# Hybrid block: modulated norms, pooling, gated delta mixing and SiLU feed-forward

A Trainium2 kernel in raw Bass, and a series of changes to it. Each change is traced through the code, then its result is given.

The kernel runs one block over 1024 tokens of width 1024, with one instruction stream per engine and named semaphores ordering the streams. Weights are loaded into rotating slots and split into a high and a low part for the projections; the pool branch is projected into PSUM banks 4 to 7, normalised per token and kept in `ypool`. The delta mixer then walks eight chunks of 128 tokens: each `body` interleaves the preparation of chunk `cc`, whose triangular inverse is built in seven levels in `Tm`, `Um` and `Xm`, with the recurrence, output projection and residual of chunk `cc - 1`. Loops handle two chunks per trip, so wait counts are expressions of the loop variable, and `Chain` counts an engine's waits on its own results. A feed-forward over 22 tiles and a final norm close the block.

## The inputs

The reference program's inputs, by name, type and shape:

~~~text
x: float32 [1, 1024, 1024]
c: float32 [1, 1024]
w_ada: float32 [1, 1024, 6144]
b_ada: float32 [1, 6144]
norm_mix_gain: float32 [1, 1024]
w_in: float32 [1, 1024, 3340]
conv_w: float32 [1, 4, 2304]
a_log: float32 [1, 6]
dt_bias: float32 [1, 6]
gdn_norm_gain: float32 [1, 128]
w_pool: float32 [1, 4, 64, 64]
pool_scale: float32 [1, 256]
w_out: float32 [1, 1024, 1024]
norm_ffn_gain: float32 [1, 1024]
w_gate_up: float32 [1, 1024, 5632]
w_down: float32 [1, 2816, 1024]
norm_final_gain: float32 [1024]
~~~

## The kernel

This version passes the check below. Parts that the changes do not touch are left out, as marked.

~~~python
import concourse.bass as bass
from concourse import mybir
from concourse.alu_op_type import AluOpType as ALU
from contextlib import ExitStack
F32 = mybir.dt.float32
F32R = mybir.dt.float32r
BF16 = mybir.dt.bfloat16
I16 = mybir.dt.int16
ACT = mybir.ActivationFunctionType
AX = mybir.AxisListType
P = 128
D_MODEL, SEQ = 1024, 1024
KT = D_MODEL // P
NC = SEQ // P
POOL_W, HEADS, HD = 256, 6, 128
GDN_W = HEADS * HD
CONV = 4
D_FF = 2816
FT = D_FF // P
IN_COLS = POOL_W + 4 * GDN_W + 2 * HEADS
EPS = 1e-6
PT = POOL_W // P
QKVT = 3 * GDN_W // P
ZT = GDN_W // P
G3 = 3
GW = G3 * P
HALF = 512
LEVELS = 7
PAD = 16
SMALL_A = 3 * KT + 6 * KT
CA_C, CA_GM, CA_GF, CA_B = 0, KT, 2 * KT, 3 * KT
CB_CONV, CB_PS, CB_GG = 0, CONV * QKVT, CONV * QKVT + PT
SMALL_B = CB_GG + 1
WINDOWS = (2, 4, 8, 16)
BA_COL = IN_COLS - P
BA_ROW = P - 2 * HEADS - 96
KB = 1024
SBUF_BASE, SBUF_END = 16512, 212832
def settled(eng, value):
    return value if isinstance(value, int) else eng.compute_val(value)
class Chain:
    def __init__(self, eng, sem):
        self.eng, self.sem, self.n, self.dyn, self.n0 = eng, sem, 0, 0, 0
    def link(self, ins):
        self.n += 1
        ins.then_inc(self.sem, 1)
        self.eng.wait_ge(self.sem, self.n + self.dyn)
    def enter(self, trip, per):
        self.n0, self.dyn = self.n, trip * per
    def leave(self, trips, per):
        assert self.n - self.n0 == per, (self.n - self.n0, per)
        self.n, self.dyn = self.n0 + trips * per, 0
def hybrid_block(nc, x, c, w_ada, b_ada, norm_mix_gain, w_in, conv_w, a_log, dt_bias, gdn_gain,
# ... lines 54 to 57 left out
    def at(name, off, free, dt=F32):
        return nc.alloc_sbuf_tensor_at(name, [P] + list(free), dt, offset=SBUF_BASE + off)
    off = [0]
    def small(name, free, dt=F32):
        n = 2 if dt == BF16 else 4
        for f in free:
            n *= f
        t = at(name, off[0], free, dt)
        off[0] += (n + 31) // 32 * 32
        assert off[0] <= 8 * KB + 512, off
        return t
# ... lines 69 to 83 left out
    NSC = 5
    S_BETA, S_G, S_EG, S_ED, S_EL = range(NSC)
# ... lines 86 to 110 left out
    WS = 4
# ... lines 112 to 116 left out
    SW = PAD + SEQ
# ... lines 118 to 136 left out
    def temp(name, free=(HEADS, P), dt=F32, alias=None):
        n = 4 * free[0] * free[1]
        o = pos[0] if alias is None else alias
        t = at(name, o, list(free), dt)
        if alias is None:
            pos[0] += n
        return t, o
# ... lines 144 to 149 left out
    NA, _ = temp("NA")
    Um = [temp(f"Um{s}")[0] for s in range(2)]
    QD = [temp(f"QD{s}")[0] for s in range(2)]
# ... lines 153 to 171 left out
    DS = 4
# ... lines 173 to 182 left out
    with ctx:
        ps = ctx.enter_context(nc.psum_tensor("ps", [P, 8, HALF], F32))
        def sem(name):
            return ctx.enter_context(nc.semaphore(name))
        def bank2(b):
            return ps[:, b:b + 2, :].rearrange("p a n -> p (a n)")
        def grp(b):
            return ps[:, b, 0:GW]
        def grp3(b):
            return ps[:, b, 0:GW].rearrange("p (h n) -> p h n", h=G3)
        def bc(t, g):
            return t[:, G3 * g:G3 * g + G3].unsqueeze(2).to_broadcast([P, G3, P])
        def flat(t, g=None):
            v = t[:, :, :] if g is None else t[:, G3 * g:G3 * g + G3, :]
            return v.rearrange("p h n -> p (h n)")
# ... lines 198 to 253 left out
                "decay_ready", "inverse_init", "kk_products", "qk_products", "na_ready", "qd_ready",
                "level_product", "inverse_updated", "inverse_transposed", "u_ready",
                "level_x_product", "level_x_ready")]
        (s_s, s_ks, s_o1, s_r, s_o1c, s_vmm, s_v, s_o2, s_sd, s_o, s_sso, s_on, s_otr, s_yf,
         s_yhi, s_ylo, s_op, s_h2, s_ssx2, s_rst2, s_xn2, s_htr, s_h2n) = [
            sem(n) for n in (
                "state_ready", "k_state_product", "q_state_product", "rhs_ready", "o1_copied",
                "v_new_product", "v_new_ready", "o2_product", "state_delta", "o_ready",
                "o_square_sums", "o_normalised", "o_transposed", "y_ready", "y_hi_ready",
                "y_lo_ready", "mix_product", "h2_ready", "h2_square_sum", "h2_rstd",
                "h2_normalised", "h2_transposed", "h2_transpose_evacuated")]
        s_wosp = sem("w_out_split")
        s_u_ld = [sem(f"gate_up_loaded{s}") for s in range(WS)]
        s_uhi = sem("gate_up_hi")
        s_ulo = sem("gate_up_lo")
        s_f_hf = sem("ffn_modulated")
        s_f_hi = sem("ffn_hi_ready")
        s_f_lo = sem("ffn_lo_ready")
        s_gu = sem("gate_up_product")
        s_sil = sem("gate_activated")
        s_hid = sem("hidden_ready")
        s_d_ld = [sem(f"down_loaded{s}") for s in range(DS)]
        s_dhi = sem("down_hi")
        s_dlo = sem("down_lo")
        s_down = sem("down_step_done")
# ... lines 279 to 287 left out
        def w_cols(t):
            return t * P if t < PT else (BA_COL if t == PT else (t - 1) * P)
        NT = PT + 1 + QKVT + ZT
# ... lines 291 to 293 left out
        def _(sp):
# ... lines 295 to 304 left out
            for t in range(NC):
                sp.dma_start(x_sl[t][:, :], x2[t * P:(t + 1) * P, :]).then_inc(s_xs[t], 16)
            sp.dma_start(al_b[:, :], a_log.to_broadcast([P, HEADS])).then_inc(s_x, 16)
            sp.dma_start(dt_b[:, :], dt_bias.to_broadcast([P, HEADS])).then_inc(s_x, 16)
            sp.dma_start(gate_m[:, :], b_ada[:, 2 * D_MODEL:3 * D_MODEL].to_broadcast(
                [P, D_MODEL])).then_inc(s_x, 16)
# ... lines 311 to 341 left out
            def stage_load(cc, s):
                sp.dma_start(stage[s][:, :, :],
                             spill3[:, :, bass.ds(cc * P, P)]).then_inc(s_stg[s], 16)
            def x_load(cc):
                sp.dma_start(xt[:, :, :].rearrange("p k n -> p (k n)"),
                             x2[bass.ds(cc * P, P), :]).then_inc(s_xin, 16)
            def h2_store(cc):
                sp.wait_ge(s_h2, cc + 1)
                sp.dma_start(h2_d[bass.ds(cc * P, P), :],
                             xt[:, :, :].rearrange("p k n -> p (k n)")).then_inc(s_h2st, 16)
            stage_load(0, 0)
            sp.dma_start(wo_raw[:, :, :],
                         wout.rearrange("(k p) n -> p k n", p=P)).then_inc(s_wo, 16)
            stage_load(1, 1)
            x_load(0)
            def step(cc, s):
                sp.wait_ge(s_yf, cc * 2)
                if s is not None:
                    stage_load(cc + 1, s)
                h2_store(cc - 1)
                sp.wait_ge(s_h2st, cc * 16)
                sp.wait_ge(s_xn2, cc)
                x_load(cc)
# ... lines 365 to 369 left out
            def gu_load(f, s, up):
                sp.dma_start(u_raw[s][:, :, :], wgu[:, bass.ds(f * P + up * D_FF, P)].rearrange(
                    "(k p) n -> p k n", p=P)).then_inc(s_u_ld[s], 16)
# ... lines 373 to 381 left out
            def d_load(k, s):
                sp.dma_start(d_raw[s][:, :], wdn[bass.ds(k * P, P), :]).then_inc(s_d_ld[s], 16)
# ... lines 384 to 398 left out
            def second_pass(first, end):
                with sp.Fori(first, end) as i:
                    for j in range(4):
                        sp.wait_ge(s_down, i * 4 + (j + 19))
                        d_load(i * 4 + j, (j + 22) % 4)
            def store(t):
                sp.wait_ge(s_fin, t + 1)
                sp.dma_start(out2[t * P:(t + 1) * P, :], fin[t % 4][:, :]).then_inc(s_out, 16)
# ... lines 407 to 419 left out
        def _(pool):
# ... lines 421 to 446 left out
                    w = WINDOWS[2 * t + hf]
                    rows = slice(64 * hf, 64 * hf + 64)
                    for j in range(w - 1):
                        g.memset(rcnt[rows, t, j:j + 1], 1.0 / (j + 1))
                    ch.link(g.memset(rcnt[rows, t, w - 1:PAD], 1.0 / w))
            g.memset(seqb[0][:, 0:PAD], 0.0)
            g.memset(seqb[1][:, 0:PAD], 0.0).then_inc(s_const, 1)
            for t in range(NC):
                pool.wait_ge(s_ss, t + 1)
                g.tensor_tensor(rst[:, t:t + 1], ssx[:, t:t + 1], mhalf[:, 0:1],
                                ALU.pow).then_inc(s_rst, 1)
            def split(s, count):
                count = settled(pool, count)
                pool.wait_ge(s_const, 1)
                pool.wait_ge(s_w[s], count)
                ch.link(g.tensor_copy(w_hi[s][:, :, :], w_raw[s][:, :, :]))
                g.tensor_tensor(w_lo[s][:, :, :], w_raw[s][:, :, :],
                                w_hi[s][:, :, :].bitcast(F32), ALU.subtract).then_inc(s_wsplit, 1)
            for t in range(T0):
                split(t, 16)
            with pool.Fori(0, 6) as i:
                ch.enter(i, 4)
                for j in range(4):
                    split((3 + j) % 4, i * 16 + (16 if j == 0 else 32))
            ch.leave(6, 4)
            for h in range(2):
                pool.wait_ge(s_pst, h + 1)
                g.tensor_tensor(acc[1][:, h * HALF:(h + 1) * HALF],
                                acc[0][:, h * HALF:(h + 1) * HALF],
                                mhalf[:, 0:1].to_broadcast([P, HALF]),
                                ALU.pow).then_inc(s_psq, 1)
            pool.wait_ge(s_scr, 1)
            def p_part(cc, s, first):
                pool.wait_ge(s_ssr, cc + 1)
                g.tensor_tensor(rr[s][:, :], ssb[:, :], mhalf[:, :], ALU.pow).then_inc(s_rr, 1)
                for gr in range(2):
                    g.tensor_tensor(slg[:, G3 * gr:G3 * gr + G3, :],
                                    below[:, :].unsqueeze(1).to_broadcast([P, G3, P]),
                                    bc(sc[s][:, S_G, :], gr), ALU.mult).then_inc(s_slg, 1)
                for gr in range(2):
                    count = settled(pool, cc * 2 + (gr + 1))
                    pool.wait_ge(s_const, 1)
                    pool.wait_ge(s_arg, count)
                    g.tensor_copy(Tm[:, G3 * gr:G3 * gr + G3, :],
                                  ident[:, :].unsqueeze(1).to_broadcast([P, G3, P])
                                  ).then_inc(s_ti, 1)
                for gr in range(2):
                    e = Em[:, G3 * gr:G3 * gr + G3, :]
                    pool.wait_ge(s_exp, cc * 2 + (gr + 1))
                    ch.link(g.tensor_tensor(e, e, tri[:, :].unsqueeze(1).to_broadcast(
                        [P, G3, P]), ALU.mult))
                    g.tensor_tensor(e, e, bc(rr[s][:, HEADS:], gr), ALU.mult).then_inc(s_e, 1)
            def r_part(cc, s):
                pool.wait_ge(s_sso, cc * 2 + 2)
                ch.link(g.tensor_tensor(oc[:, 0, :], sso[:, :], rq2[s][:, :], ALU.mult))
                ch.link(g.tensor_tensor(oc[:, 1, :], oc[:, 0, :], epsh[:, :], ALU.add))
                ch.link(g.tensor_tensor(oc[:, 2, :], oc[:, 1, :], mhalf[:, 0:HEADS], ALU.pow))
                ch.link(g.tensor_tensor(oc[:, 3, :], oc[:, 2, :], rr[s][:, 0:HEADS], ALU.mult))
                for gr in range(2):
                    o = om[:, G3 * gr:G3 * gr + G3, :]
                    g.tensor_tensor(o, o, bc(oc[:, 3, :], gr), ALU.mult).then_inc(s_on, 1)
            def r_tail(cc):
                pool.wait_ge(s_ssx2, cc + 1)
                g.tensor_tensor(rst2[:, 0:1], ssx2[:, 1:2], mhalf[:, 0:1],
                                ALU.pow).then_inc(s_rst2, 1)
            def body(cc, s):
                p_part(cc, s, False)
                r_part(cc - 1, 1 - s)
                r_tail(cc - 1)
            p_part(0, 0, True)
            pool.wait_ge(s_wo, 16)
            for k in range(KT):
                ch.link(g.tensor_copy(wo_hi[:, k, :], wo_raw[:, k, :]))
                g.tensor_tensor(wo_lo[:, k, :], wo_raw[:, k, :], wo_hi[:, k, :].bitcast(F32),
                                ALU.subtract).then_inc(s_wosp, 1)
            PER = 2 * (2 + 4)
            with pool.Fori(0, 3) as i:
                ch.enter(i, PER)
                body(i * 2 + 1, 1)
                body(i * 2 + 2, 0)
            ch.leave(3, PER)
            body(7, 1)
            r_part(7, 1)
            r_tail(7)
            for t in range(NC):
                pool.wait_ge(s_fss, t + 1)
                g.tensor_tensor(ssf[:, NC + t:NC + t + 1], ssf[:, t:t + 1], mhalf[:, 0:1],
                                ALU.pow).then_inc(s_frs, 1)
        @block.scalar
        def _(act):
# ... lines 537 to 547 left out
            for t in range(NC):
                act.wait_ge(s_xtr, t + 1)
                a.activation(hn_f[:, :, t * P:(t + 1) * P],
                             bank2(2 * (t % 2)).rearrange("p (k n) -> p k n", k=KT),
                             ACT.Copy).then_inc(s_xev, 1)
            for k in range(KT):
                act.wait_ge(s_hf, k + 1)
                a.activation(hn_hi[:, k, :], hn_f[:, k, :], ACT.Copy).then_inc(s_hhi, 1)
            def evac(t, slot, used):
                act.wait_ge(s_proj, t + 1)
                if used is not None:
                    act.wait_ge(*used)
                a.activation(seqb[slot][:, PAD:], bank2(2 * slot), ACT.Copy).then_inc(s_evac, 1)
            evac(0, 0, None)
            evac(1, 1, None)
            act.wait_ge(s_proj, 3)
            act.wait_ge(s_seq, 1)
            a.activation(seqb[0][0:32, PAD:], bank2(0)[96:128, :], ACT.Copy).then_inc(s_evac, 1)
            def ada_load(k):
                for s in range(2):
                    act.wait_ge(s_ada_used, k * 2 + (KT - 1 + s))
                    act.dma_start(ada_w[s][:, :],
                                  wada[bass.ds(k * P, P), (2 + 2 * s) * D_MODEL:
                                       (4 + 2 * s) * D_MODEL]).then_inc(s_ada[s], 16)
            def spill(n, slot):
                act.dma_start(qkvz_d[bass.ds(n, 1), :, :].rearrange("a p n -> p (a n)"),
                              act_o[slot][:, :]).then_inc(s_spill[slot], 16)
# ... lines 575 to 598 left out
            with act.Fori(0, 3) as i:
                for j in range(2):
# ... lines 601 to 607 left out
                    spill(n, 1 - slot)
            act.wait_ge(s_pmm, 1)
            act.wait_ge(s_conv, QKVT)
            for t in range(PT):
                ch.link(a.activation(ypool[:, t, :], bank2(4 + 2 * t), ACT.Copy))
                a.activation(seqb[t][:, PAD:], ypool[:, t, :], ACT.Square).then_inc(s_pss, 1)
            act.wait_ge(s_sp, 1)
            a.activation(spt[:, 0, :, :], spt[:, 0, :, :], ACT.Exp, scale=-1.0).then_inc(s_spa, 1)
# ... lines 616 to 629 left out
            def squares(cc, s, dma):
                act.wait_ge(s_stg[s], dma)
                if cc is not None:
                    act.wait_ge(s_u, cc * (2 * LEVELS))
                a.activation(flat(sqb), stage[s][:, 0:2 * HEADS, :].rearrange(
                    "p h n -> p (h n)"), ACT.Square).then_inc(s_sq, 1)
            def p_kbT(cc, s):
                for gr in range(2):
                    act.wait_ge(s_kbtr, cc * 2 + (gr + 1))
                    a.activation(flat(KbT[s], gr), grp(2 * gr), ACT.Copy).then_inc(s_kbT, 1)
            def p_exp(cc, guard):
                for gr in range(2):
                    act.wait_ge(s_arg, cc * 2 + (gr + 1))
                    if guard:
                        act.wait_ge(s_qd, cc * 2)
                    a.activation(flat(Em, gr), grp(2 * gr + 1), ACT.Exp).then_inc(s_exp, 1)
            def level_u(cc, s, lv):
                for gr in range(2):
                    act.wait_ge(s_utr, cc * (2 * LEVELS) + (2 * lv + gr + 1))
                    a.activation(flat(Um[s], gr), grp(2 * gr), ACT.Copy).then_inc(s_u, 1)
            def level_x(cc, lv):
                for gr in range(2):
                    act.wait_ge(s_xmm, cc * (2 * LEVELS - 2) + (2 * (lv - 1) + gr + 1))
                    a.activation(flat(Xm, gr), grp(2 * gr), ACT.Copy).then_inc(s_xc, 1)
            def r_o1(cc, guard):
                for gr in range(2):
                    act.wait_ge(s_o1, cc * 2 + (gr + 1))
                    if guard:
                        act.wait_ge(s_ylo, cc * 2)
                    a.activation(flat(om, gr), grp(5 + 2 * gr), ACT.Copy).then_inc(s_o1c, 1)
            def r_v(cc):
                for gr in range(2):
                    act.wait_ge(s_vmm, cc * 2 + (gr + 1))
                    a.activation(flat(Rm, gr), grp(4 + 2 * gr), ACT.Copy).then_inc(s_v, 1)
            def r_sso(cc):
                for gr in range(2):
                    act.wait_ge(s_o, cc * 2 + (gr + 1))
                    for h in range(G3 * gr, G3 * gr + G3):
                        last = a.activation(junk2[:, h, :], om[:, h, :], ACT.Square,
                                            accum_out=sso[:, h:h + 1])
                    last.then_inc(s_sso, 1)
            def r_yhi(cc):
                a.activation(y_hi[:, 0:PT, :], ypool[:, :, bass.ds(cc * P, P)],
                             ACT.Copy).then_inc(s_yhi, 1)
                for gr in range(2):
                    act.wait_ge(s_yf, cc * 2 + (gr + 1))
                    a.activation(y_hi[:, PT + G3 * gr:PT + G3 * gr + G3, :],
                                 om[:, G3 * gr:G3 * gr + G3, :], ACT.Copy).then_inc(s_yhi, 1)
            def r_ssx(cc):
                act.wait_ge(s_h2, cc + 1)
                a.activation(flat(junk2), flat(xt), ACT.Square,
                             accum_out=ssx2[:, 0:1]).then_inc(s_h2sq, 1)
            def r_h2n(cc):
                for h in range(2):
                    act.wait_ge(s_htr, cc * 2 + (h + 1))
                    a.activation(h2n_f[:, 4 * h:4 * h + 4, bass.ds(cc * P, P)],
                                 ps[:, 4 + 2 * h, :].rearrange("p (k n) -> p k n", k=4),
                                 ACT.Copy).then_inc(s_h2n, 1)
            def body(cc, s, dma):
                squares(cc, s, dma)
                r_o1(cc - 1, True if not isinstance(cc, int) or cc > 1 else True)
                p_kbT(cc, s)
                p_exp(cc, True)
                r_v(cc - 1)
                level_u(cc, s, 0)
                r_sso(cc - 1)
                for lv in range(1, LEVELS):
                    level_x(cc, lv)
                    level_u(cc, s, lv)
                    if lv == 2:
                        r_yhi(cc - 1)
                r_ssx(cc - 1)
                r_h2n(cc - 1)
            squares(None, 0, 16)
            p_kbT(0, 0)
            p_exp(0, False)
            level_u(0, 0, 0)
            for lv in range(1, LEVELS):
                level_x(0, lv)
                level_u(0, 0, lv)
            with act.Fori(0, 3) as i:
                body(i * 2 + 1, 1, i * 16 + 16)
                body(i * 2 + 2, 0, i * 16 + 32)
            body(7, 1, 64)
            r_o1(7, True)
            r_v(7)
            r_sso(7)
            r_yhi(7)
            r_ssx(7)
            r_h2n(7)
            def f_hi(k):
                act.wait_ge(s_f_hf, k + 1)
                a.activation(h2n_hi[:, k, :], h2n_f[:, k, :], ACT.Copy).then_inc(s_f_hi, 1)
            def u_hi_copy(s, dma):
                act.wait_ge(s_u_ld[s], dma)
                a.activation(u_hi[s][:, :, :], u_raw[s][:, :, :], ACT.Copy).then_inc(s_uhi, 1)
            u_hi_copy(0, 16)
            u_hi_copy(1, 16)
# ... lines 728 to 731 left out
            def silu(f, guard):
                act.wait_ge(s_gu, f + 1)
                if guard:
                    act.wait_ge(s_hid, f)
                a.activation(silu_t[:, :], bank2(silu.b), ACT.Silu).then_inc(s_sil, 1)
            silu.b = 0
            act.wait_ge(s_h2, NC)
# ... lines 739 to 758 left out
            def d_hi_copy(k, h, s, dma, used):
                act.wait_ge(s_d_ld[s], dma)
                if used is not None:
                    act.wait_ge(s_down, used)
                a.activation(d_hi[s][:, :], d_raw[s][:, :], ACT.Copy)
                a.activation(a_hi[s][:, :], hid[:, bass.ds(k, 1), h * HALF:(h + 1) * HALF].rearrange(
                    "p a n -> p (a n)"), ACT.Copy).then_inc(s_dhi, 1)
            act.wait_ge(s_hid, FT)
            act.wait_ge(s_gu, FT)
# ... lines 768 to 774 left out
            def out_sq(t):
                act.wait_ge(s_fh, t + 1)
                a.activation(fjunk[:, :], h_re[t % 4][:, :], ACT.Square,
                             accum_out=ssf[:, t:t + 1]).then_inc(s_fsq, 1)
            for n in range(24, 28):
                d_hi_copy(n - FT, 1, n % 4, 16 * (n // 4 + 1), n - 3)
# ... lines 781 to 791 left out
        def _(dve):
# ... lines 793 to 816 left out
            def modulation(mc, gc, base, gain, waitv):
                dve.wait_ge(s_ada_mm, waitv)
                ch.link(v.tensor_tensor(mc[:, :], ps[:, 7, 0:2 * KT],
                                        cols_a[:, CA_B + base:CA_B + base + 2 * KT], ALU.add))
                ch.link(v.scalar_tensor_tensor(out=gc[:, :], in0=mc[:, KT:2 * KT], scalar=1.0,
                                               in1=cols_a[:, gain:gain + KT], op0=ALU.add,
                                               op1=ALU.mult))
# ... lines 824 to 891 left out
            def ada_rest(k, first):
                ccol = cols_a[:, bass.ds(k + CA_C, 1)]
                for s in range(2):
# ... lines 895 to 899 left out
                    else:
                        dve.wait_ge(s_ada_used, k * 2 + (KT - 1 + s))
                        v.scalar_tensor_tensor(out=dst, in0=ada_w[s][:, :], scalar=ccol, in1=dst,
                                               op0=ALU.mult, op1=ALU.add).then_inc(s_ada_used, 1)
            for n in range(2):
                conv.guard = None
# ... lines 906 to 919 left out
            for gt, gate in enumerate((gate_m, gate_f)):
                dve.wait_ge(s_gmm, gt + 1)
                v.tensor_tensor(gate[:, :], gate[:, :], bank2(4), ALU.add).then_inc(s_gev, 1)
            aa = ba[:, :, HEADS:2 * HEADS]
            ch.link(v.tensor_tensor(spt[:, 1, :, :], aa,
# ... lines 925 to 930 left out
                                    ALU.add))
            ch.link(v.reciprocal(allsc[:, :, S_BETA, :], allsc[:, :, S_BETA, :]))
            v.tensor_scalar(spt[:, 0, :, :], spt[:, 0, :, :], 1.0, None, ALU.add).then_inc(s_sp, 1)
            ch.link(v.tensor_scalar(spt[:, 1, :, :], spt[:, 1, :, :], 0.0, None, ALU.max))
            dve.wait_ge(s_spa, 4)
            ch.link(v.tensor_tensor(spt[:, 2, :, :], spt[:, 1, :, :], spt[:, 0, :, :], ALU.add))
            ch.link(v.tensor_tensor(spt[:, 1, :, :], spt[:, 2, :, :],
                                    al_b[:, :].unsqueeze(1).to_broadcast([P, NC, HEADS]),
                                    ALU.mult))
            ch.link(v.tensor_scalar(spt[:, 0, :, :], spt[:, 1, :, :], -1.0, None, ALU.mult))
            v.tensor_copy(allsc[:, :, S_G, :], spt[:, 0, :, :]).then_inc(s_sp, 1)
            dve.wait_ge(s_pmm, 2)
            for h in range(2):
                v.tensor_scalar(acc[0][:, h * HALF:(h + 1) * HALF], ps[:, 4 + h, :],
                                1.0 / POOL_W, EPS, ALU.mult, ALU.add).then_inc(s_pst, 1)
            dve.wait_ge(s_psq, 2)
            for t in range(PT):
                last = v.scalar_tensor_tensor(out=ypool[:, t, :], in0=ypool[:, t, :],
                                              scalar=cols_b[:, CB_PS + t:CB_PS + t + 1],
                                              in1=acc[1][:, 0:SEQ], op0=ALU.mult, op1=ALU.mult)
                last.then_inc(s_prs, 1)
            dve.wait_ge(s_ex, 1)
            v.memset(Sm[:, :, :], 0.0).then_inc(s_scr, 1)
            def p_head(cc, s):
                dve.wait_ge(s_vtr, cc * 2 + 2)
                ch.link(v.tensor_copy(sc[s][:, :, :], allsc[:, bass.ds(cc, 1), :, :].rearrange(
                    "p a b h -> p (a b) h")))
                v.tensor_scalar(ssb[:, :], ps[:, 3, GW:GW + 2 * HEADS], EPS, None,
                                ALU.add).then_inc(s_ssr, 1)
                for gr in range(2):
                    v.tensor_tensor(Vb[s][:, G3 * gr:G3 * gr + G3, :], grp3(2 * gr + 1),
                                    bc(sc[s][:, S_BETA, :], gr), ALU.mult).then_inc(s_vb, 1)
            def p_k(cc, s):
                dve.wait_ge(s_rr, cc + 1)
                rk = rr[s][:, HEADS:2 * HEADS]
                rq = rr[s][:, 0:HEADS]
                v.scalar_tensor_tensor(out=nbk[:, :], in0=rk, scalar=-1.0,
                                       in1=sc[s][:, S_BETA, :], op0=ALU.mult, op1=ALU.mult)
                v.scalar_tensor_tensor(out=rq2[s][:, :], in0=rq,
                                       scalar=1.0 / HD, in1=rq, op0=ALU.mult, op1=ALU.mult)
                ch.link(v.tensor_tensor(kdec[:, :], rk, sc[s][:, S_ED, :], ALU.mult))
                for gr in range(2):
                    v.tensor_tensor(kb[:, G3 * gr:G3 * gr + G3, :], grp3(2 * gr), bc(nbk, gr),
                                    ALU.mult)
                    v.tensor_tensor(Kd[s][:, G3 * gr:G3 * gr + G3, :], grp3(2 * gr),
                                    bc(kdec, gr), ALU.mult).then_inc(s_kdd, 1)
            def p_na(cc, s):
                for gr in range(2):
                    dve.wait_ge(s_kk, cc * 2 + (gr + 1))
                    dve.wait_ge(s_e, cc * 2 + (gr + 1))
                    v.tensor_tensor(flat(NA, gr), grp(2 * gr), flat(Em, gr),
                                    ALU.mult).then_inc(s_na, 1)
                for gr in range(2):
                    dve.wait_ge(s_qk, cc * 2 + (gr + 1))
                    v.tensor_tensor(flat(QD[s], gr), grp(2 * gr + 1), flat(Em, gr),
                                    ALU.mult).then_inc(s_qd, 1)
            def level_t(cc, lv):
                for gr in range(2):
                    count = settled(dve, cc * (2 * LEVELS) + (2 * lv + gr + 1))
                    dve.wait_ge(s_const, 2)
                    dve.wait_ge(s_y, count)
                    if lv == 0:
                        dve.wait_ge(s_ti, cc * 2 + (gr + 1))
                    v.copy_predicated(Tm[:, G3 * gr:G3 * gr + G3, :],
                                      lmask[:, lv, :].bitcast(I16).unsqueeze(1).to_broadcast(
                                          [P, G3, P]), grp3(2 * gr + 1)).then_inc(s_t, 1)
            def r_rhs(cc, s):
                for gr in range(2):
                    dve.wait_ge(s_ks, cc * 2 + (gr + 1))
                    for n in range(G3):
                        h = G3 * gr + n
                        last = v.scalar_tensor_tensor(
                            out=Rm[:, h, :], in0=ps[:, 4 + 2 * gr, n * P:(n + 1) * P],
# ... lines 1004 to 1023 left out
            def r_y(cc, s):
# ... lines 1025 to 1034 left out
                for gr in range(2):
                    dve.wait_ge(s_yhi, cc * 3 + (gr + 2))
                    r = slice(PT + G3 * gr, PT + G3 * gr + G3)
                    v.tensor_tensor(y_lo[:, r, :], om[:, G3 * gr:G3 * gr + G3, :],
                                    y_hi[:, r, :].bitcast(F32), ALU.subtract).then_inc(s_ylo, 1)
            def r_h2(cc):
                dve.wait_ge(s_op, cc + 1)
                x_ = flat(xt)
                t_ = flat(xn2)
                v.tensor_tensor(t_[:, 0:HALF], ps[:, 4, :], gate_m[:, 0:HALF], ALU.mult)
                ch.link(v.tensor_tensor(t_[:, HALF:], ps[:, 6, :], gate_m[:, HALF:], ALU.mult))
                dve.wait_ge(s_xin, cc * 16 + 16)
                v.tensor_tensor(x_, x_, t_, ALU.add).then_inc(s_h2, 1)
            def r_xn(cc):
                dve.wait_ge(s_h2sq, cc + 1)
                v.tensor_scalar(ssx2[:, 1:2], ssx2[:, 0:1], 1.0 / D_MODEL, EPS, ALU.mult,
                                ALU.add).then_inc(s_ssx2, 1)
                dve.wait_ge(s_rst2, cc + 1)
                v.tensor_scalar(flat(xn2), flat(xt), rst2[:, 0:1], None,
                                ALU.mult).then_inc(s_xn2, 1)
            def body(cc, s):
                p_head(cc, s)
                r_rhs(cc - 1, 1 - s)
                p_k(cc, s)
                p_na(cc, s)
                r_state(cc - 1, 1 - s)
                level_t(cc, 0)
                level_t(cc, 1)
                level_t(cc, 2)
                r_y(cc - 1, 1 - s)
                for lv in range(3, 7):
                    level_t(cc, lv)
                r_h2(cc - 1)
                r_xn(cc - 1)
            p_head(0, 0)
            p_k(0, 0)
            p_na(0, 0)
            for lv in range(LEVELS):
                level_t(0, lv)
            PER = 2 * 3
            with dve.Fori(0, 3) as i:
                ch.enter(i, PER)
                body(i * 2 + 1, 1)
                body(i * 2 + 2, 0)
            ch.leave(3, PER)
            body(7, 1)
            r_rhs(7, 1)
            r_state(7, 1)
            r_y(7, 1)
            r_h2(7)
            r_xn(7)
            def u_lo_sub(s, n):
                dve.wait_ge(s_uhi, n)
                v.tensor_tensor(u_lo[s][:, :, :], u_raw[s][:, :, :],
                                u_hi[s][:, :, :].bitcast(F32), ALU.subtract).then_inc(s_ulo, 1)
            u_lo_sub(0, 1)
            u_lo_sub(1, 2)
# ... lines 1092 to 1095 left out
            def hidden(f, b):
                dve.wait_ge(s_sil, f + 1)
                v.tensor_tensor(hid[:, bass.ds(f, 1), :].rearrange("p a n -> p (a n)"),
                                silu_t[:, :], bank2(b + 2), ALU.mult).then_inc(s_hid, 1)
            with dve.Fori(0, FT // 2 - 1) as i:
                hidden(i * 2, 0)
# ... lines 1102 to 1108 left out
            def d_lo_sub(k, h, s, n):
                dve.wait_ge(s_dhi, n)
                v.tensor_tensor(d_lo[s][:, :], d_raw[s][:, :], d_hi[s][:, :].bitcast(F32),
                                ALU.subtract)
                v.tensor_tensor(a_lo[s][:, :],
                                hid[:, bass.ds(k, 1), h * HALF:(h + 1) * HALF].rearrange(
                                    "p a n -> p (a n)"), a_hi[s][:, :].bitcast(F32),
                                ALU.subtract).then_inc(s_dlo, 1)
            with dve.Fori(0, 5) as i:
                for j in range(4):
# ... lines 1119 to 1122 left out
            def residual(t):
# ... lines 1124 to 1133 left out
                v.tensor_tensor(h_re[t % 4][:, :], h_re[t % 4][:, :], fin[t % 4][:, :],
                                ALU.add).then_inc(s_fh, 1)
            def finish(t):
                dve.wait_ge(s_fsq, t + 1)
                v.tensor_scalar(ssf[:, t:t + 1], ssf[:, t:t + 1], 1.0 / D_MODEL, EPS,
                                ALU.mult, ALU.add).then_inc(s_fss, 1)
                dve.wait_ge(s_frs, t + 1)
                v.scalar_tensor_tensor(out=fin[t % 4][:, :], in0=h_re[t % 4][:, :],
# ... lines 1142 to 1158 left out
        def _(pe):
# ... lines 1160 to 1163 left out
            t_.transpose(ps[:, 6, P:P + SMALL_B], rows_b[0:SMALL_B, :],
                         ident[0:SMALL_B, 0:SMALL_B]).then_inc(s_rows_tr, 1)
            for t in range(NC):
                pe.wait_ge(s_xn, t + 1)
# ... lines 1168 to 1173 left out
            def ada_columns(base):
                for n in range(2 * KT):
                    last = t_.matmul(ps[:, 7, n:n + 1],
                                     ada_acc[:, base + n * P:base + (n + 1) * P],
                                     ones[:, 0:1], start=True, stop=True)
                last.then_inc(s_ada_mm, 1)
# ... lines 1180 to 1220 left out
                                             gt * 3 * D_MODEL + (b + 1) * HALF],
                                     start=True, stop=True)
                last.then_inc(s_gmm, 1)
            pe.wait_ge(s_gev, 2)
            pe.wait_ge(s_x, 128)
            pe.wait_ge(s_cs, 1)
            for t in range(PT):
                for b in range(2):
                    last = t_.matmul(ps[:, 4 + 2 * t + b, :], wpb[:, t, :],
                                     ypool[:, t, b * HALF:(b + 1) * HALF], start=True, stop=True)
            last.then_inc(s_pmm, 1)
            pe.wait_ge(s_pss, PT)
            for b in range(2):
                for t in range(PT):
                    last = t_.matmul(ps[:, 4 + b, :], ones[:, :],
                                     seqb[t][:, PAD + b * HALF:PAD + (b + 1) * HALF],
                                     start=(t == 0), stop=(t == PT - 1))
            last.then_inc(s_pmm, 1)
            pe.wait_ge(s_sp, 3)
            pe.wait_ge(s_evac, NT)
            n48 = NC * HEADS
            for n, m in enumerate((tri, below, ones)):
                last = t_.matmul(ps[:, 0, n * n48:(n + 1) * n48], m[:, :],
                                 spt[:, 0, :, :].rearrange("p c h -> p (c h)"),
                                 start=True, stop=True)
            last.then_inc(s_gmx, 1)
            pe.wait_ge(s_scr, 1)
            def p_tr(cc, s, dma):
                pe.wait_ge(s_stg[s], dma)
                for gr in range(2):
                    if not (isinstance(cc, int) and cc == 0):
                        pe.wait_ge(s_u, cc * (2 * LEVELS) + (gr - 1))
                    for n in range(G3):
                        last = t_.transpose(ps[:, 2 * gr, n * P:(n + 1) * P],
# ... lines 1255 to 1266 left out
            def p_kb(cc):
                for gr in range(2):
                    pe.wait_ge(s_kdd, cc * 2 + (gr + 1))
                    for n in range(G3):
                        last = t_.transpose(ps[:, 2 * gr, n * P:(n + 1) * P],
                                            kb[:, G3 * gr + n, :], ident[:, :])
                    last.then_inc(s_kbtr, 1)
            def p_arg(cc):
                for gr in range(2):
                    pe.wait_ge(s_slg, cc * 2 + (gr + 1))
                    pe.wait_ge(s_vb, cc * 2 + (gr + 1))
                    for n in range(G3):
                        last = t_.matmul(ps[:, 2 * gr + 1, n * P:(n + 1) * P],
                                         slg[:, G3 * gr + n, :], tri[:, :], start=True, stop=True)
                    last.then_inc(s_arg, 1)
            def p_kk(cc, s):
                for gr in range(2):
# ... lines 1284 to 1298 left out
            def level_y0(cc):
                for gr in range(2):
                    pe.wait_ge(s_na, cc * 2 + (gr + 1))
                    pe.wait_ge(s_qd, cc * 2 + (gr + 1))
                    for n in range(G3):
                        last = t_.transpose(ps[:, 2 * gr + 1, n * P:(n + 1) * P],
                                            NA[:, G3 * gr + n, :], ident[:, :])
                    last.then_inc(s_y, 1)
            def level_x(cc, lv):
                for gr in range(2):
                    pe.wait_ge(s_u, cc * (2 * LEVELS) + (2 * (lv - 1) + gr + 1))
                    for n in range(G3):
                        h = G3 * gr + n
                        last = t_.matmul(ps[:, 2 * gr, n * P:(n + 1) * P], NA[:, h, :],
                                         Tm[:, h, :], start=True, stop=True)
                    last.then_inc(s_xmm, 1)
            def level_y(cc, s, lv):
                for gr in range(2):
                    pe.wait_ge(s_xc, cc * (2 * LEVELS - 2) + (2 * (lv - 1) + gr + 1))
                    for n in range(G3):
                        h = G3 * gr + n
                        last = t_.matmul(ps[:, 2 * gr + 1, n * P:(n + 1) * P], Um[s][:, h, :],
                                         Xm[:, h, :], start=True, stop=True)
                    last.then_inc(s_y, 1)
            def level_tr(cc, lv):
                for gr in range(2):
                    pe.wait_ge(s_t, cc * (2 * LEVELS) + (2 * lv + gr + 1))
                    for n in range(G3):
                        last = t_.transpose(ps[:, 2 * gr, n * P:(n + 1) * P],
                                            Tm[:, G3 * gr + n, :], ident[:, :])
                    last.then_inc(s_utr, 1)
# ... lines 1330 to 1368 left out
            def r4(cc):
                for gr in range(2):
                    pe.wait_ge(s_on, cc * 2 + (gr + 1))
                    for n in range(G3):
                        last = t_.transpose(ps[:, 5 + 2 * gr, n * P:(n + 1) * P],
                                            om[:, G3 * gr + n, :], ident[:, :])
                    last.then_inc(s_otr, 1)
# ... lines 1376 to 1389 left out
            def r6(cc):
                pe.wait_ge(s_xn2, cc + 1)
                for h in range(2):
                    for n in range(4):
                        last = t_.transpose(ps[:, 4 + 2 * h, n * P:(n + 1) * P],
                                            xn2[:, 4 * h + n, :], ident[:, :])
                    last.then_inc(s_htr, 1)
            def body(cc, s, dma, first):
                mix.first = first
                p_tr(cc, s, dma)
                r1(cc - 1, 1 - s, first)
                p_kb(cc)
                p_arg(cc)
                r2(cc - 1, 1 - s)
                p_kk(cc, s)
                r3(cc - 1, 1 - s)
                level_y0(cc)
                level_tr(cc, 0)
                level_x(cc, 1)
                level_y(cc, s, 1)
                level_tr(cc, 1)
                level_x(cc, 2)
                level_y(cc, s, 2)
                level_tr(cc, 2)
                r4(cc - 1)
                for lv in range(3, LEVELS):
                    level_x(cc, lv)
                    if lv < 6:
                        mix(cc - 1, 3 * (lv - 3))
                    level_y(cc, s, lv)
                    if lv < 6:
                        mix(cc - 1, 3 * (lv - 3) + 1)
                    level_tr(cc, lv)
                    if lv < 5:
                        mix(cc - 1, 3 * (lv - 3) + 2)
                r6(cc - 1)
# ... lines 1426 to 1500 left out
_INS = ["x", "c", "w_ada", "b_ada", "norm_mix_gain", "w_in", "conv_w", "a_log", "dt_bias",
        "gdn_norm_gain", "w_pool", "pool_scale", "w_out", "norm_ffn_gain", "w_gate_up", "w_down",
        "norm_final_gain"]
def kernel(**inputs):
# ... lines 1505 to 1509 left out
    for name in _INS:
        arr = _np.ascontiguousarray(inputs[name])
        arrays[f"in_{name}"] = arr
        args.append(nc.dram_tensor(f"in_{name}", arr.shape, F32, kind="ExternalInput").ap())
    args.append(nc.dram_tensor("out_0", (1, SEQ, D_MODEL), F32, kind="ExternalOutput").ap())
    args.append(nc.dram_tensor("qkvz_spill", (QKVT + ZT, P, SEQ), F32).ap())
    args.append(nc.dram_tensor("h2_spill", (SEQ, D_MODEL), F32).ap())
# ... lines 1517 to 1520 left out
~~~

## The check

Each version is built for the chip and then run in the instruction-level simulator with its race detector on. The run must end, and the outputs must be finite and agree with the reference within bounds. A version can fail by a data race (a PSUM bank conflict among them), a semaphore race, a deadlock, NaN or inf, wrong values, a read of memory that it has not written, or a refusal by the build. The simulator fills memory that was never written with NaN and refuses most reads of bytes that still belong to an earlier tile.

## Change 1, to the kernel above

~~~diff
--- before.py
+++ after.py
@@ -687,7 +687,7 @@
                                  ACT.Copy).then_inc(s_h2n, 1)
             def body(cc, s, dma):
                 squares(cc, s, dma)
-                r_o1(cc - 1, True if not isinstance(cc, int) or cc > 1 else True)
+                r_o1(cc - 1, not (isinstance(cc, int) and cc == 1))
                 p_kbT(cc, s)
                 p_exp(cc, True)
                 r_v(cc - 1)
@@ -707,7 +707,9 @@
             for lv in range(1, LEVELS):
                 level_x(0, lv)
                 level_u(0, 0, lv)
-            with act.Fori(0, 3) as i:
+            body(1, 1, 16)
+            body(2, 0, 32)
+            with act.Fori(1, 3) as i:
                 body(i * 2 + 1, 1, i * 16 + 16)
                 body(i * 2 + 2, 0, i * 16 + 32)
             body(7, 1, 64)
@@ -947,7 +949,7 @@
             for t in range(PT):
                 last = v.scalar_tensor_tensor(out=ypool[:, t, :], in0=ypool[:, t, :],
                                               scalar=cols_b[:, CB_PS + t:CB_PS + t + 1],
-                                              in1=acc[1][:, 0:SEQ], op0=ALU.mult, op1=ALU.mult)
+                                              in1=bank2(6), op0=ALU.mult, op1=ALU.mult)
                 last.then_inc(s_prs, 1)
             dve.wait_ge(s_ex, 1)
             v.memset(Sm[:, :, :], 0.0).then_inc(s_scr, 1)
~~~

The change peels the Scalar engine's first two chunk bodies out of their loop, drops the `s_ylo` wait for chunk 1, and scales `ypool` by `bank2(6)` instead of `acc[1]`. Two things are to be checked: whether `om` has no pending reader when `r_o1(0, False)` writes it, and whether `bank2(6)` holds the inverse root when the Vector engine multiplies `ypool`.

`r_o1(0, True)` would wait with `act.wait_ge(s_ylo, cc * 2)` for a count of 0, which is met from the start. With `False` that wait is gone and no order is lost, so `om` stands exactly as it did. The written-out bodies cover chunks 1 and 2, and `Fori(1, 3)` covers 3 to 6 with `s_stg` counts 32, 48, 48 and 64, the same series the full loop gave.

The pool product goes to `ps[:, 4 + 2 * t + b, :]`, so tile `t = 1` lies in banks 6 and 7. Scalar copies it into `ypool[:, 1, :]`, but a copy leaves the banks as they are. The sums of squares go to `ps[:, 4 + b, :]`, banks 4 and 5; Vector puts the mean in `acc[0]`, and Pool puts the inverse root in `acc[1]`. From there until `pe.wait_ge(s_scr, 1)` the Tensor engine writes only bank 0.

At `s_psq` 2, `bank2(6)` therefore holds the raw product of tile 1. Tile 0 is multiplied by tile 1, and tile 1 is squared. Nothing is normalised, `r_yhi` hands `ypool` on to `y_hi`, and the output disagrees with the reference.

Verdict: it gives wrong values.

Result: the version gave wrong values.

~~~text
output 0 (1, 1024, 1024): relative error 7.340e-01 (under 2e-2 is asked for); farthest at (0, 311, 619): -4.532767295837402 for 4.931498050689697
~~~

## Change 2, to the kernel above

~~~diff
--- before.py
+++ after.py
@@ -687,7 +687,7 @@
                                  ACT.Copy).then_inc(s_h2n, 1)
             def body(cc, s, dma):
                 squares(cc, s, dma)
-                r_o1(cc - 1, True if not isinstance(cc, int) or cc > 1 else True)
+                r_o1(cc - 1, not (isinstance(cc, int) and cc == 1))
                 p_kbT(cc, s)
                 p_exp(cc, True)
                 r_v(cc - 1)
@@ -707,7 +707,9 @@
             for lv in range(1, LEVELS):
                 level_x(0, lv)
                 level_u(0, 0, lv)
-            with act.Fori(0, 3) as i:
+            body(1, 1, 16)
+            body(2, 0, 32)
+            with act.Fori(1, 3) as i:
                 body(i * 2 + 1, 1, i * 16 + 16)
                 body(i * 2 + 2, 0, i * 16 + 32)
             body(7, 1, 64)
@@ -986,9 +988,8 @@
                                     ALU.mult).then_inc(s_qd, 1)
             def level_t(cc, lv):
                 for gr in range(2):
-                    count = settled(dve, cc * (2 * LEVELS) + (2 * lv + gr + 1))
                     dve.wait_ge(s_const, 2)
-                    dve.wait_ge(s_y, count)
+                    dve.wait_ge(s_y, cc * (2 * LEVELS) + (2 * lv + gr + 1))
                     if lv == 0:
                         dve.wait_ge(s_ti, cc * 2 + (gr + 1))
                     v.copy_predicated(Tm[:, G3 * gr:G3 * gr + G3, :],
~~~

The change peels two Scalar engine bodies out of the loop, drops the `s_ylo` wait for chunk 1, and gives `level_t` its `s_y` count as a direct expression. Two things are to be checked: whether the peeled and looped bodies together wait for the same `s_stg` and `s_ylo` counts, and whether `level_t`'s `s_y` wait behind `s_const` builds and holds for the current count.

`squares(None, 0, 16)` takes slot 0 at 16. The peeled calls wait for 16 on slot 1 and 32 on slot 0. `Fori(1, 3)` gives `i` as 1 and 2: chunks 3 and 5 wait on slot 1 for 32 and 48, chunks 4 and 6 on slot 0 for 48 and 64, and `body(7, 1, 64)` closes slot 1. Each slot thus sees 16, 32, 48, 64.

For `s_ylo`, `r_o1(cc - 1, ...)` waits for 2 at chunk 2 and for 4, 6, 8, 10, 12 at chunks 3 to 7. Only chunk 1 passes `False`, and the wait it loses asked for `0 * 2`, which is always met.

On the Vector engine, `level_t` now waits for `cc * (2 * LEVELS) + (2 * lv + gr + 1)` behind `dve.wait_ge(s_const, 2)`. The Tensor engine raises `s_y` twice in `level_y0` and twice in each of six `level_y` calls, 14 per chunk, so the target is the current group's product. `p_na` already puts two expression waits in a row on this engine, so the form builds, and `copy_predicated` still follows both waits.

Verdict: it passes the check.

Result: the version passed the check.

## Change 3, on top of change 2

~~~diff
--- before.py
+++ after.py
@@ -263,6 +263,7 @@
                 "y_lo_ready", "mix_product", "h2_ready", "h2_square_sum", "h2_rstd",
                 "h2_normalised", "h2_transposed", "h2_transpose_evacuated")]
         s_wosp = sem("w_out_split")
+        s_wohi = sem("w_out_hi")
         s_u_ld = [sem(f"gate_up_loaded{s}") for s in range(WS)]
         s_uhi = sem("gate_up_hi")
         s_ulo = sem("gate_up_lo")
@@ -469,12 +470,9 @@
                 for j in range(4):
                     split((3 + j) % 4, i * 16 + (16 if j == 0 else 32))
             ch.leave(6, 4)
-            for h in range(2):
-                pool.wait_ge(s_pst, h + 1)
-                g.tensor_tensor(acc[1][:, h * HALF:(h + 1) * HALF],
-                                acc[0][:, h * HALF:(h + 1) * HALF],
-                                mhalf[:, 0:1].to_broadcast([P, HALF]),
-                                ALU.pow).then_inc(s_psq, 1)
+            pool.wait_ge(s_pst, 1)
+            g.tensor_tensor(ssf[:, NC:2 * NC], ssf[:, 0:NC], mhalf[:, 0:NC],
+                            ALU.pow).then_inc(s_psq, 1)
             pool.wait_ge(s_scr, 1)
             def p_part(cc, s, first):
                 pool.wait_ge(s_ssr, cc + 1)
@@ -514,11 +512,6 @@
                 r_part(cc - 1, 1 - s)
                 r_tail(cc - 1)
             p_part(0, 0, True)
-            pool.wait_ge(s_wo, 16)
-            for k in range(KT):
-                ch.link(g.tensor_copy(wo_hi[:, k, :], wo_raw[:, k, :]))
-                g.tensor_tensor(wo_lo[:, k, :], wo_raw[:, k, :], wo_hi[:, k, :].bitcast(F32),
-                                ALU.subtract).then_inc(s_wosp, 1)
             PER = 2 * (2 + 4)
             with pool.Fori(0, 3) as i:
                 ch.enter(i, PER)
@@ -700,13 +693,19 @@
                         r_yhi(cc - 1)
                 r_ssx(cc - 1)
                 r_h2n(cc - 1)
+            def wo_hi_copy(k):
+                a.activation(wo_hi[:, k, :], wo_raw[:, k, :], ACT.Copy).then_inc(s_wohi, 1)
             squares(None, 0, 16)
             p_kbT(0, 0)
             p_exp(0, False)
             level_u(0, 0, 0)
+            act.wait_ge(s_wo, 16)
             for lv in range(1, LEVELS):
                 level_x(0, lv)
+                for k in ((0, 1) if lv == 1 else (lv,)):
+                    wo_hi_copy(k)
                 level_u(0, 0, lv)
+            wo_hi_copy(KT - 1)
             body(1, 1, 16)
             body(2, 0, 32)
             with act.Fori(1, 3) as i:
@@ -942,14 +941,13 @@
             ch.link(v.tensor_scalar(spt[:, 0, :, :], spt[:, 1, :, :], -1.0, None, ALU.mult))
             v.tensor_copy(allsc[:, :, S_G, :], spt[:, 0, :, :]).then_inc(s_sp, 1)
             dve.wait_ge(s_pmm, 2)
-            for h in range(2):
-                v.tensor_scalar(acc[0][:, h * HALF:(h + 1) * HALF], ps[:, 4 + h, :],
-                                1.0 / POOL_W, EPS, ALU.mult, ALU.add).then_inc(s_pst, 1)
-            dve.wait_ge(s_psq, 2)
+            v.tensor_scalar(ssf[:, 0:NC], ps[:, 4, 0:NC], 1.0 / POOL_W, EPS, ALU.mult,
+                            ALU.add).then_inc(s_pst, 1)
+            dve.wait_ge(s_pmm, 3)
             for t in range(PT):
                 last = v.scalar_tensor_tensor(out=ypool[:, t, :], in0=ypool[:, t, :],
                                               scalar=cols_b[:, CB_PS + t:CB_PS + t + 1],
-                                              in1=acc[1][:, 0:SEQ], op0=ALU.mult, op1=ALU.mult)
+                                              in1=bank2(6), op0=ALU.mult, op1=ALU.mult)
                 last.then_inc(s_prs, 1)
             dve.wait_ge(s_ex, 1)
             v.memset(Sm[:, :, :], 0.0).then_inc(s_scr, 1)
@@ -988,8 +986,9 @@
                                     ALU.mult).then_inc(s_qd, 1)
             def level_t(cc, lv):
                 for gr in range(2):
+                    count = settled(dve, cc * (2 * LEVELS) + (2 * lv + gr + 1))
                     dve.wait_ge(s_const, 2)
-                    dve.wait_ge(s_y, cc * (2 * LEVELS) + (2 * lv + gr + 1))
+                    dve.wait_ge(s_y, count)
                     if lv == 0:
                         dve.wait_ge(s_ti, cc * 2 + (gr + 1))
                     v.copy_predicated(Tm[:, G3 * gr:G3 * gr + G3, :],
@@ -1067,11 +1066,19 @@
                     level_t(cc, lv)
                 r_h2(cc - 1)
                 r_xn(cc - 1)
+            def wo_lo_sub(k):
+                dve.wait_ge(s_wohi, k + 1)
+                v.tensor_tensor(wo_lo[:, k, :], wo_raw[:, k, :], wo_hi[:, k, :].bitcast(F32),
+                                ALU.subtract).then_inc(s_wosp, 1)
             p_head(0, 0)
             p_k(0, 0)
             p_na(0, 0)
-            for lv in range(LEVELS):
+            level_t(0, 0)
+            for lv in range(1, LEVELS):
                 level_t(0, lv)
+                wo_lo_sub(lv - 1)
+            wo_lo_sub(KT - 2)
+            wo_lo_sub(KT - 1)
             PER = 2 * 3
             with dve.Fori(0, 3) as i:
                 ch.enter(i, PER)
@@ -1231,11 +1238,17 @@
                                      ypool[:, t, b * HALF:(b + 1) * HALF], start=True, stop=True)
             last.then_inc(s_pmm, 1)
             pe.wait_ge(s_pss, PT)
-            for b in range(2):
+            for n in range(NC):
                 for t in range(PT):
-                    last = t_.matmul(ps[:, 4 + b, :], ones[:, :],
-                                     seqb[t][:, PAD + b * HALF:PAD + (b + 1) * HALF],
+                    last = t_.matmul(ps[:, 4, n:n + 1],
+                                     seqb[t][:, PAD + n * P:PAD + (n + 1) * P], ones[:, 0:1],
                                      start=(t == 0), stop=(t == PT - 1))
+            last.then_inc(s_pmm, 1)
+            pe.wait_ge(s_psq, 1)
+            for n in range(NC):
+                last = t_.matmul(bank2(6)[:, n * P:(n + 1) * P],
+                                 ssf[:, NC + n:NC + n + 1].to_broadcast([P, P]), ident[:, :],
+                                 start=True, stop=True)
             last.then_inc(s_pmm, 1)
             pe.wait_ge(s_sp, 3)
             pe.wait_ge(s_evac, NT)
~~~

The change computes the pool norm per token in `ssf`, broadcasts it into `bank2(6)` by matmul, moves the `w_out` split to the Scalar and Vector engines, and restores `settled` in `level_t`. Two things are to be checked: whether `bank2(6)` holds each token's inverse root at `s_pmm` 3, and whether `s_wohi` and `s_wosp` order `wo_hi` and `wo_lo` ahead of their readers.

For token block `n`, two matmuls of `seqb[t]` columns against `ones[:, 0:1]` leave each token's sum of squares in `ps[:, 4, n:n + 1]`. Each pair ends before the next `start=True`, which by the Trainium skill (PSUM — Partial Sum Buffer) clears written-bits and leaves data, so finished columns survive. Vector fills `ssf[:, 0:NC]` at `s_pmm` 2, Pool takes the root at `s_pst` 1, and the Tensor engine waits for `s_psq` 1. The broadcast column `NC + n` against `ident` puts token `n * P + j` in column `j` of every partition. Banks 6 and 7 were copied out before `s_pss` 2, so `bank2(6)` is right at `s_pmm` 3.

Scalar copies `k` as 0 and 1, then `lv`, then 7: eight `s_wohi` increments in order. `wo_lo_sub(k)` waits for `k + 1`. From level 2 on, `level_t(0, lv)` stands behind `wo_lo_sub(lv - 2)`, whose copy Scalar issues before any wait on that level, so no circle closes. The eight `s_wosp` increments keep their `k` order, each behind both writes. `settled` yields the same `s_y` target.

Verdict: it passes the check.

Result: the version passed the check.

## Change 4, on top of change 3

~~~diff
--- before.py
+++ after.py
@@ -947,7 +947,7 @@
             for t in range(PT):
                 last = v.scalar_tensor_tensor(out=ypool[:, t, :], in0=ypool[:, t, :],
                                               scalar=cols_b[:, CB_PS + t:CB_PS + t + 1],
-                                              in1=bank2(6), op0=ALU.mult, op1=ALU.mult)
+                                              in1=acc[1][:, 0:SEQ], op0=ALU.mult, op1=ALU.mult)
                 last.then_inc(s_prs, 1)
             dve.wait_ge(s_ex, 1)
             v.memset(Sm[:, :, :], 0.0).then_inc(s_scr, 1)
~~~

The change makes the Vector engine scale `ypool` by `acc[1]` again, while the norm is still computed through `ssf` and `bank2(6)`. Two things are to be checked: whether `acc[1]` holds the pool norm's inverse root once `s_pmm` reaches 3, and whether every earlier access to `acc[1]` and every later write of `bank2(6)` stays ordered around this multiply.

In the version it starts from, the mean square goes to `ssf[:, 0:NC]`, Pool's power goes to `ssf[:, NC:2 * NC]`, and eight matmuls against `ident` spread it over `bank2(6)`, ending in the third `s_pmm` increment. The step to that version took out the Vector line that put the mean square in `acc[0]` and the Pool line that put its power in `acc[1]`. At `s_pmm` 3 the root is therefore in `bank2(6)`, and `acc[1]` holds whatever earlier work, in lines not printed, left there. `ypool` is multiplied by `acc[1][:, 0:SEQ]`, a factor unrelated to any token's mean square.

The order is intact. The multiply stands behind `s_pmm` 3, which follows `s_psq` 1, `s_pst` 1, `s_pmm` 2 and `s_pss` 2, and Scalar raises `s_pss` only after `act.wait_ge(s_conv, QKVT)`, 18 increments. Later chunk writes to banks 6 and 7 stand behind `pe.wait_ge(s_scr, 1)`, which the Vector `memset` of `Sm` raises after the multiplies.

Only the factor is wrong: `r_yhi` copies the badly scaled `ypool` into `y_hi`, and the output leaves its bounds.

Verdict: it gives wrong values.

Result: the version gave wrong values.

~~~text
output 0 (1, 1024, 1024): relative error 6.411e-01 (under 2e-2 is asked for); farthest at (0, 640, 940): 4.965837001800537 for -6.006221294403076
~~~
